# A change to a kernel

A Trainium2 kernel in raw Bass. Each change is traced through the code before it is run; then its result is given, and at the end why.

## The inputs

From the reference program:

~~~python
D_MODEL = 1024
BATCH = 1
SEQ = 256
DEPTH = 1
POOL_GROUPS = 4
POOL_WINDOWS = (2, 4, 8, 16)
POOL_GROUP_W = 128
POOL_W = POOL_GROUPS * POOL_GROUP_W
POOL_OUT_GROUP_W = D_MODEL // POOL_GROUPS
ATTN_HEADS = 16
HEAD_DIM = 64
ATTN_W = ATTN_HEADS * HEAD_DIM
Q_BLOCK = 128
N_BRANCH = 2
IN_W = POOL_W + 3 * ATTN_W + ATTN_HEADS + N_BRANCH * D_MODEL
PEER_HEADS = 8
N_KEYS = 128
N_EXPERTS = N_KEYS * N_KEYS
PEER_HALF = 128
PEER_KEY_DIM = 2 * PEER_HALF
PEER_TOPK = 16
TOK_CHUNK = 128
N_MOD = 6
EPS = 1e-6
NEG_INF = -1e30
DEPTH_2 = 2
N_A_LAYERS = DEPTH_2 // 2
N_B_LAYERS = DEPTH_2 - N_A_LAYERS
D_FF = 2816
RWKV_HEAD = 64
RWKV_HEADS = D_MODEL // RWKV_HEAD
LORA_DECAY = 64
LORA_AAA = 64
LORA_GATE = 160
RWKV_LN_EPS = 64e-5
N_SHIFT_MIX = 6
DIFF_HEAD = 64
DIFF_HEADS = D_MODEL // (2 * DIFF_HEAD)
DIFF_V_HEAD = 2 * DIFF_HEAD
NORM_EPS = 1e-6
SUBLN_EPS = 1e-5
_drawn_inputs = setup_inputs
def setup_inputs(seed=0):
    out = dict(first_inputs(seed))
    for name, value in second_inputs(seed + 1).items():
        if name != "x":
            out[name + "_2"] = value
    return out
def setup_inputs(seed=0):
    import zlib
    import numpy as np
    out = dict(_drawn_inputs(seed))
    spreads = {}
    factors = {'norm1_g': 3.675,
     'pool_scale': 4.824,
     'norm2_g': 8.656,
     'ffn_norm_2': 3.25,
     'mix_norm_2': 4.357,
     'rwkv_w1_2': 7.176,
     'rwkv_w2_2': 6.918,
     'rwkv_a0_2': 4.648,
     'rwkv_k_k_2': 64.0,
     'rwkv_k_a_2': 8.0,
     'rwkv_ln_g_2': 64.0,
     'rwkv_ln_b_2': 64.0,
     'kv_norm_2': 44.414,
     'k_norm_2': 52.389,
     'diff_q_norm_2': 64.0,
     'diff_subln_2': 64.0,
     'diff_lambda_2': 3.587}
    for name, (base, spread) in spreads.items():
        noise = np.random.default_rng([zlib.crc32(name.encode()), seed]).standard_normal(out[name].shape)
        drawn = base * np.exp(spread * noise) if base else spread * noise
        out[name] = __import__('jax').numpy.asarray(drawn.astype(out[name].dtype))
    for name, factor in factors.items():
        out[name] = (out[name] * factor).astype(out[name].dtype)
    return out
~~~

## The kernel

This version passes the check below. Parts that the changes do not touch are left out, as marked.

~~~python
import math
from contextlib import ExitStack
import concourse.bass as bass
from concourse import mybir
F32 = mybir.dt.float32
F32R = mybir.dt.float32r
U32 = mybir.dt.uint32
I32 = mybir.dt.int32
ALU = mybir.AluOpType
ACT = mybir.ActivationFunctionType
AXX = mybir.AxisListType.X
P = 128
D = 1024
T = 256
KT = D // P
TT = T // P
WRING = 3
SLOTW = 2048
# ... lines 19 to 21 left out
HEADS, DH = 16, 64
# ... lines 23 to 34 left out
BASE, NSLOTS = {}, 0
# ... lines 36 to 38 left out
def projection_number(n):
    return n - 33 * sum(n >= BASE[f"ffn{f}"] + 33 for f in range(4))
# ... lines 41 to 49 left out
        self.engine, self.done, self.count = engine, done, 0
# ... lines 51 to 56 left out
def build_program(nc, A, out):
    ctx = ExitStack()
    with ctx:
# ... lines 60 to 62 left out
        def S(name):
            if name not in sems:
                sems[name] = ctx.enter_context(nc.semaphore(name))
            return sems[name]
        w_raw = [sb(f"w_raw{i}", [P, SLOTW]) for i in range(WRING)]
        w_hi = [sb(f"w_hi{i}", [P, SLOTW], F32R) for i in range(WRING)]
        w_lo = [sb(f"w_lo{i}", [P, SLOTW], F32R) for i in range(WRING)]
# ... lines 70 to 77 left out
        ident = sb("ident", [P, P])
# ... lines 79 to 89 left out
        bank = [ctx.enter_context(nc.psum_tensor(f"bank{i}", [P, 512], F32)) for i in range(8)]
# ... lines 91 to 107 left out
        low16, low_far, up16, up_strict, up_incl = (wkv_masks[:, i, 0:DH] for i in range(5))
# ... lines 109 to 243 left out
            def upto(self, n):
                while self.next <= min(n, NSLOTS - 1):
                    m = self.next
                    split_hi(self.act, m, m % WRING, slot_landed(m))
                    self.next += 1
# ... lines 249 to 251 left out
            def upto(self, n):
                while self.next <= min(n, NSLOTS - 1):
                    split_lo(self.dve, self.next, self.next % WRING)
                    self.next += 1
# ... lines 256 to 267 left out
        def fresh_products(pe, b, wh, wl, hi, lo, mode, ready, late_low=None):
            hi_ready, lo_ready = ready
            def product(part, k, w, a, first, last):
                if mode == "F":
                    lhs, rhs = w[:, k, part * P:(part + 1) * P], a[:, k, :]
                else:
                    lhs, rhs = a[:, k, part * P:(part + 1) * P], w[:, k, :]
                return pe.matmul(b[:, part * CW:(part + 1) * CW], lhs, rhs, start=first, stop=last, skip_group_check=True)
# ... lines 276 to 291 left out
        def project(pe, n, hi, lo, mode, ready=None):
# ... lines 293 to 304 left out
            for part in range(2):
                for k in range(KT):
                    for m, (wp, ap) in enumerate(((wh, hi), (wh, lo), (wl, hi))):
                        if mode == "F":
                            lhs, rhs = wp[:, k, part * P:(part + 1) * P], ap[:, k, :]
                        else:
                            lhs, rhs = ap[:, k, part * P:(part + 1) * P], wp[:, k, :]
# ... lines 312 to 356 left out
        def norm_turn(pe, n):
            ready = norm_parts(n)
# ... lines 359 to 378 left out
        def norm_dve(dve, n, scale):
# ... lines 380 to 382 left out
            for kp in range(4):
# ... lines 384 to 389 left out
                for k in (2 * kp, 2 * kp + 1):
                    src = bank[4 + kp][:, (k % 2) * T:(k % 2 + 1) * T]
# ... lines 392 to 480 left out
        def ffn_pe(pe, f):
            base = BASE[f"ffn{f}"]
            norm = FFN_NORM[f]
            def gate_up(n, half, r, b, ready=None):
                pe.wait_ge(S("w_lo"), n + 1)
                wh, wl = (w[r][:, :].rearrange("p (k c) -> p k c", k=4) for w in (w_hi, w_lo))
                def product(j, tt, w, a, first, last):
                    k = 4 * half + j
                    return pe.matmul(bank[b + tt][:, :], a[:, k, tt * P:(tt + 1) * P], w[:, j, :],
                                     start=first and half == 0, stop=last and half == 1, skip_group_check=True)
# ... lines 491 to 528 left out
            def step(i):
# ... lines 530 to 599 left out
        def ffn_act(act, f, hi):
# ... lines 601 to 619 left out
            def step(i, split, b):
# ... lines 621 to 668 left out
        def ffn_dve(dve, f, lo):
# ... lines 670 to 692 left out
            def step(i, split, b, last=False):
# ... lines 694 to 739 left out
            if f == 0:
                dve.wait_ge(S("mix_squares"), 4 * ROOTS.index(3) + 2)
                first = mix_squares[:, 0:2, :]
# ... lines 743 to 755 left out
        def rows(v):
# ... lines 757 to 846 left out
        def mod_turn_pe(pe, b):
# ... lines 848 to 856 left out
            to = bank[0] if b == 0 else mod_bank[b]
# ... lines 858 to 885 left out
        def mod_columns(dve, b, g0, count, c0):
            dve.wait_ge(S("mod_turn"), MOD_TURN[f"tr{b}"])
            src = (bank[0] if b == 0 else mod_bank[b])[:, :].rearrange("p (j q) -> p j q", q=P)
# ... lines 889 to 924 left out
        def block1_pe(pe):
# ... lines 926 to 942 left out
            def scores(p):
# ... lines 944 to 953 left out
                for qt in range(TT):
                    n_keys = P * (qt + 1)
                    for e in range(2):
                        ch = slice(DH * e, DH * (e + 1))
# ... lines 958 to 980 left out
            def values(p):
# ... lines 982 to 984 left out
                for qt, j, kt in ((0, 0, 0), (1, 1, 0), (1, 2, 1)):
                    for e in range(2):
                        h, ch = 2 * p + e, slice(DH * e, DH * (e + 1))
# ... lines 988 to 1005 left out
        def forget_softplus(act):
# ... lines 1007 to 1020 left out
            act.activation(negf_hi[:, P:384], negf, ACT.Copy).then_inc(S("att_consts"), 1)
        def block1_gate_out(act, n):
            j = n - WIN
            if Q0 <= n < K0:
                b, free = evac_ready(act, n)
                act.activation(qT[:, 2 * j:2 * j + 2, :], b[:, :], ACT.Copy, scale=DH ** -0.5).then_inc(free, 1)
# ... lines 1027 to 1032 left out
        def block1_act(act, hi):
# ... lines 1034 to 1053 left out
            def copy_out(h):
# ... lines 1055 to 1057 left out
                act.activation(att_pT[:, h % 4, :], bank[4 + h % 2][:, 0:384], ACT.Copy).then_inc(S("att_pT"), 1)
            def y1_hi(kp):
                act.wait_ge(S("att_out"), 2 * kp + 2)
                act.activation(hh[:, 2 * kp:2 * kp + 2, :], hf[:, 2 * kp:2 * kp + 2, :], ACT.Copy).then_inc(S("y1_hi"), 1)
# ... lines 1062 to 1106 left out
        def pooled_gate(dve):
            dve.wait_ge(S(f"proj_free{projection_number(GB0 - 1) % 2}"), projection_number(GB0 - 1) // 2 + 1)
            dve.wait_ge(S(f"proj_free{projection_number(GB0 - 2) % 2}"), projection_number(GB0 - 2) // 2 + 1)
# ... lines 1110 to 1171 left out
        def pool_windows(dve, o):
            win = big[:, 7 * SLOTW:8 * SLOTW].rearrange("p (b g t) -> p b g t", b=2, g=4)
            src = upool
            for b, free in ((projection_number(U0) % 2, projection_number(U0) // 2 + 1),
                            (projection_number(U0 + 1) % 2, projection_number(U0 + 1) // 2 + 1)):
                dve.wait_ge(S(f"proj_free{b}"), free)
            for level in range(4):
                shift, dst = 1 << level, win[:, level % 2, :, :]
# ... lines 1180 to 1183 left out
                src = dst
# ... lines 1185 to 1200 left out
        def residual_gated(dve, lo, base, gate_bc):
            tmp = big[:, 0:2 * 512].rearrange("p (b a c) -> p b a c", b=2, a=TT)
            for j in range(4):
# ... lines 1204 to 1207 left out
                dve.tensor_tensor(tmp[:, j % 2], two, gate_bc[:, j * CW:(j + 1) * CW].unsqueeze(1)
                                  .to_broadcast([P, TT, CW]), ALU.mult).then_inc(free, 1)
                dve.wait_ge(free, projection_number(base + j) // 2 + 1)
                dve.tensor_tensor(part, part, tmp[:, j % 2], ALU.add).then_inc(S("x_ready"), 1)
        def residual_features(dve, lo, base):
            for j in range(4):
# ... lines 1214 to 1217 left out
                dve.wait_ge(free, projection_number(base + j) // 2 + 1)
# ... lines 1219 to 1266 left out
        def peer_pe(pe):
# ... lines 1268 to 1293 left out
            def query_piece(n, piece):
# ... lines 1295 to 1297 left out
                if piece == 0:
                    pe.wait_ge(S("w_lo"), n + 1)
                    pe.wait_ge(S(f"proj_free{number % 2}"), number // 2)
                part, pair = divmod(piece, KT // 2)
# ... lines 1302 to 1327 left out
        def keys_act(act):
            for g in range(4):
                act.wait_ge(S("keys_tr"), g + 1)
                act.activation(keysT[:, 4 * g:4 * g + 4, :], bank[4 + g][:, :], ACT.Copy).then_inc(S("keysT"), 1)
        def peer_act(act, hi):
# ... lines 1333 to 1338 left out
            def query_out(h):
# ... lines 1340 to 1342 left out
                act.activation(query[:, h % 2], b[:, :], ACT.Copy).then_inc(S("query"), 1)
# ... lines 1344 to 1572 left out
        RKV = BASE["rkv"]
# ... lines 1574 to 1577 left out
        rT, kkT, keyT, vT, sig, aT = fm(bigs(3)), fm(bigs(1)), fm(bigs(4)), fm(bigs(5)), fm(bigs(6)), fm(bigs(7))
# ... lines 1579 to 1586 left out
        CHUNK, CHUNKS = 64, T // 64
        chunk_mid = small[:, 0:KT * CHUNKS]
        carry = small[:, 32:32 + (CHUNKS - 1) * KT]
# ... lines 1590 to 1592 left out
        tok_bk = bigs(6).rearrange("p (b w c) -> p b w c", b=2, w=2)
        v_tok = w_raw[(RKV + 12) % WRING][:, :].rearrange("p (c n) -> p c n", c=CHUNKS)
        y_tok = hf[:, :, :].rearrange(flat)
# ... lines 1596 to 1598 left out
        spare = bigs(2).rearrange("p (m n) -> p m n", m=4)
        chain_flat = w_raw[(RKV + 13) % WRING][:, :].rearrange("p (m n) -> p m n", m=4)
        state = chain_flat[:, 3]
        def group(flat512, g):
            return flat512[:, g * T:(g + 1) * T]
        def wkv_matrices(c, g):
# ... lines 1605 to 1629 stand in the diff
                      head_rows[:, :]):
                o(pool.memset(m, 1.0))
            o.wait()
            def keep(m, pattern, base, mult, op):
# ... lines 1634 to 1654 left out
        def lora_loads(pool):
            pool.wait_ge(S("x_ready"), XREADY[2])
            for dst, src in ((lw1, A["rwkv_w1_2"][0].rearrange("(k p) c -> p k c", p=P)),
# ... lines 1658 to 1661 left out
                pool.dma_start(dst, src).then_inc(S("lora_w"), 16)
# ... lines 1663 to 1700 left out
        def rwkv_pe(pe):
            pe.wait_ge(S("square_sum"), 2)
            for k in (0, 1, 4, 5, 6, 7):
                if k >= 4 and k % 2 == 0:
                    pe.wait_ge(S("mix_squares"), 4 * ROOTS.index(3) + k // 2 + 1)
# ... lines 1706 to 1723 left out
            for m in range(3):
                pe.wait_ge(S("lora_act"), m + 1)
                for kp in range(4):
# ... lines 1727 to 1729 left out
                    for k in (2 * kp, 2 * kp + 1):
                        o_ = bank[4 + q % 2][:, (k % 2) * T:(k % 2 + 1) * T]
                        cols = slice(k * P, (k + 1) * P)
# ... lines 1733 to 1739 left out
            for n in range(RKV + 4, RKV + 8):
                project(pe, n, hh, hl, "F")
            for j in range(4):
                project(pe, RKV + 8 + j, hh, hl, "F", fresh(pe, "mix_hi", 5, 2, "mix_v") if j == 0 else None)
                if j == 0:
                    pe.wait_ge(S("masks"), 1)
                    pe.wait_ge(S("lora_out_read"), 12)
# ... lines 1747 to 1752 stand in the diff
                for k in (2 * kp, 2 * kp + 1):
                    for g in range(2):
                        ch = slice(g * DH, (g + 1) * DH)
# ... lines 1756 to 1782 stand in the diff
                        mm.then_inc(S("mix_turned"), 1)
            keep_warm(pe, 7)
# ... lines 1785 to 1884 stand in the diff
                    m = wkv_matrices(c, g)
                    pool.wait_ge(S("wkv_dt"), 2 * c + g + 1)
                    pool.tensor_tensor(m["T"].rearrange("p (j n) -> p j n", j=4), m["Dt"].rearrange("p (j n) -> p j n", j=4),
                                       ident64.unsqueeze(1).to_broadcast([P, 4, DH]), ALU.add).then_inc(S("wkv_t"), 1)
        def y_chunk(flat2048, c):
            return flat2048[:, c * 512:(c + 1) * 512].rearrange("p (g d) -> p g d", d=DH)
        def y_columns(stat32, c):
# ... lines 1892 to 1898 stand in the diff
            o.wait()
            dve.tensor_tensor(y_chunk(y_tok, c), y_chunk(y_tok, c),
                              y_columns(y_mean, c).unsqueeze(2).to_broadcast([P, KT, DH]), ALU.subtract)\
               .then_inc(S("y_centred"), 1)
        def y_square_act(act, c):
            act.wait_ge(S("y_centred"), c + 1)
            act.activation(bigs(2)[:, c * 512:(c + 1) * 512], y_tok[:, c * 512:(c + 1) * 512], ACT.Square)\
               .then_inc(S("y_square"), 1)
        def y_square_sum(dve, c):
            dve.wait_ge(S("y_square"), c + 1)
            return dve.tensor_reduce(y_columns(y_stat, c), y_chunk(bigs(2), c), AXX, ALU.add)
        def wkv_dve(dve):
            def heads(m):
# ... lines 1912 to 1953 stand in the diff
                xf_piece(act, 3, kp)
                act.activation(mix_squares[:, 2 * kp:2 * kp + 2, :], xf[:, 2 * kp:2 * kp + 2, :], ACT.Square)\
                   .then_inc(S("mix_squares"), 1)
            rms_root(act, 3)
            def mix_hi(i, position):
                act.wait_ge(S("mixed"), position - 1)
                act.wait_ge(S("slot_done"), RKV + 4 * i)
                act.activation(hh[:, :, :], mixed[(position - 1) % 2], ACT.Copy).then_inc(S("mix_hi"), 1)
            def mix_r_own(kp):
                act.wait_ge(S("norm_hf"), 8 + kp + 1)
                for k in (2 * kp, 2 * kp + 1):
                    a = act.activation(mixed[0][:, k, :], hf[:, k, :], ACT.Copy, scale=one_minus_mu[:, k:k + 1])
# ... lines 1966 to 1975 left out
            for j in range(4):
                hi.upto(RKV + j + 2)
                b, free = evac_ready(act, RKV + j)
                act.activation(rT[:, 2 * j:2 * j + 2, :], b[:, :], ACT.Copy).then_inc(free, 1)
# ... lines 1980 to 1982 left out
            act.activation(mid_a, bank[3][LORA:2 * LORA, 0:T], ACT.Copy).then_inc(S("lora_act"), 1)
# ... lines 1984 to 1987 left out
            for q in range(12):
# ... lines 1989 to 1992 left out
                for k in (2 * kp, 2 * kp + 1):
                    src = bank[4 + q % 2][:, (k % 2) * T:(k % 2 + 1) * T]
# ... lines 1995 to 2002 left out
            for j in range(4):
                hi.upto(RKV + 4 + j + 2)
                if j == 3:
                    act.wait_ge(S("mixed"), 5)
                    act.wait_ge(S("slot_done"), RKV + 8)
# ... lines 2008 to 2012 left out
                for k in (2 * j, 2 * j + 1):
                    src = b[:, (k % 2) * T:(k % 2 + 1) * T]
# ... lines 2015 to 2030 left out
            act.activation(carry, carry, ACT.Exp, scale=-DECAY)
            act.activation(hf[:, :, :], hf[:, :, :], ACT.Exp, scale=-DECAY).then_inc(S("decays"), 1)
            act.activation(sig, sig, ACT.Exp, scale=-DECAY).then_inc(S("decays"), 1)
            def values_out(j):
                b, free = evac_ready(act, RKV + 8 + j)
                act.activation(vT[:, 2 * j:2 * j + 2, :], b[:, :], ACT.Copy).then_inc(free, 1)
            hi.upto(RKV + 11)
            values_out(0)
            hi.upto(RKV + 12)
            values_out(1)
# ... lines 2041 to 2050 stand in the diff
            act.wait_ge(S("y_ms"), 1)
            act.activation(y_stat, y_stat, ACT.Sqrt).then_inc(S("y_root"), 1)
            for kp in range(4):
                act.wait_ge(S("mix_turned"), kp + 1)
                for k in (2 * kp, 2 * kp + 1):
# ... lines 2056 to 2058 left out
            for kp in range(4):
                act.wait_ge(S("mix_scaled"), kp + 1)
                act.activation(hh[:, 2 * kp:2 * kp + 2, :], scratch[:, 2 * kp:2 * kp + 2, :], ACT.Copy)\
                   .then_inc(S("mix_out_hi"), 1)
            hi.upto(BASE["rwkv_o"] + 5)
        def rwkv_dve(dve, lo, o):
# ... lines 2065 to 2082 left out
            def mix(position, m):
                to = mixed_g if position == 4 else mixed[(position - 1) % 2]
# ... lines 2085 to 2126 left out
            steps = carry.rearrange("p (c k) -> p c k", k=KT)
# ... lines 2128 to 2137 left out
            o(dve.tensor_tensor(keyT, keyT, scratch, ALU.mult))
            head_inverse_dve(dve, 0)
            o.wait()
            for k in range(KT):
                v = dve.scalar_tensor_tensor(out=scratch[:, k, :], in0=rT[:, k, :], scalar=col("r_k", k),
                                             in1=keyT[:, k, :], op0=ALU.mult, op1=ALU.mult)
            v.then_inc(S("bonus_rk"), 1)
            lo.upto(RKV + 11)
            head_scale_dve(dve, 0, kkT, 1.0)
            lo.upto(RKV + 12)
            dve.wait_ge(S("head_normed"), 4)
            o(dve.tensor_tensor(aT, aT, kkT, ALU.mult))
            dve.wait_ge(S("decays"), 1)
# ... lines 2151 to 2163 stand in the diff
                part = vT[:, 2 * kp:2 * kp + 2, :]
                dve.tensor_tensor(part, part, bank[4 + kp][:, :], ALU.mult).then_inc(S("bonus_v"), 1)
            wkv_dve(dve)
            for c in range(CHUNKS - 1):
                o(y_square_sum(dve, c))
            y_centre(dve, CHUNKS - 1)
            o(y_square_sum(dve, CHUNKS - 1))
# ... lines 2171 to 2175 left out
            for c in range(CHUNKS):
                dve.tensor_tensor(y_chunk(y_tok, c), y_chunk(y_tok, c),
# ... lines 2178 to 2193 left out
        def head_out(dve, n, values, j):
# ... lines 2195 to 2197 left out
            dve.wait_ge(free, projection_number(n) // 2 + 1)
# ... lines 2199 to 2281 left out
        def subln_rstd_pool(pool):
            o = pool_order[0]
            ss = o_ss.rearrange("p (a h) -> p a h", a=TT)
            for half in range(2):
# ... lines 2286 to 2289 left out
                pool.tensor_tensor(part, part, stat[:, 6:7].unsqueeze(1).to_broadcast([P, TT, 4]), ALU.pow).then_inc(S("o_ms"), 1)
        def diff_pe(pe):
# ... lines 2292 to 2311 left out
            def scores(h):
                for c in range(2):
                    if h >= 1:
                        pe.wait_ge(S("df_masked"), 2 * h - 1 + c)
                    ch = slice(DH * c, DH * (c + 1))
# ... lines 2317 to 2336 left out
            def turn_out_half(half):
                pe.wait_ge(S("mix_normed"), CHUNKS + 1 + half)
# ... lines 2339 to 2344 left out
            for h in range(DIFF_HEADS + 3):
# ... lines 2346 to 2349 left out
                if h == DIFF_HEADS + 2:
                    for b in range(2):
                        pe.wait_ge(S(f"proj_free{b}"), (projection_number(BASE["diff_o"]) + 1 - b) // 2)
# ... lines 2353 to 2359 left out
        def diff_act(act, hi):
# ... lines 2361 to 2381 left out
            def copy_out(h):
# ... lines 2383 to 2385 left out
                act.activation(df_pT[:, h % 2, :], bank[4 + h % 2][:, 0:384], ACT.Copy).then_inc(S("att_pT"), 1)
            def outputs(h):
# ... lines 2388 to 2390 left out
                for qt in range(TT):
                    src, inv = bank[6 + h % 2][:, qt * P:(qt + 1) * P], df_inv[:, h % 3, 0, qt:qt + 1]
# ... lines 2393 to 2408 left out
        def diff_dve(dve, lo, o):
# ... lines 2410 to 2470 left out
            def normalise(half):
                dve.wait_ge(S("o_ms"), half + 1)
                heads = slice(4 * half, 4 * half + 4)
# ... lines 2474 to 2489 left out
        def _(sp):
            for name, count in PHASES:
                if name.startswith("ffn"):
                    ffn_sp(sp, int(name[3]))
                elif name == "w_in":
                    front_sp(sp)
# ... lines 2496 to 2502 stand in the diff
                cols = slice(half * 512, (half + 1) * 512)
                sp.wait_ge(S("out_ready"), part + 1)
                sp.dma_start(out[0].rearrange("(a p) d -> p a d", p=P)[:, tt, cols], out_tok[:, tt, cols])\
                  .then_inc(S("stored"), 16)
            sp.wait_ge(S("stored"), 16 * 4)
        @block.gpsimd
        def _(pool):
# ... lines 2510 to 2525 left out
        def _(act):
# ... lines 2527 to 2538 left out
        def _(dve):
# ... lines 2540 to 2551 left out
        def _(pe):
# ... lines 2553 to 2581 left out
~~~

## The check

Each version is built for the chip and then run in the instruction-level simulator with its race detector on. The run must end, and the outputs must be finite and agree with the reference within bounds. A version can fail by a data race, a semaphore race, a deadlock, NaN or inf, wrong values, a read of memory that it has not written, or a refusal by the build. The simulator fills memory that was never written with NaN and refuses most reads of bytes that still belong to an earlier tile.

## Change 1, to the kernel above

~~~diff
--- before.py
+++ after.py
@@ -1605,25 +1605,45 @@
             t_inv, n_1, n_2, key_mix, key_out, beta_out = (group(kept[:, c % 2, m], g) for m in range(6))
             return dict(T=t_inv, N1=n_1, N2=n_2, K=key_mix, RK=key_out, RB=beta_out, D=group(spare[:, 0], g),
                         Dt=group(spare[:, 1], g), D2=group(spare[:, 2], g), D2t=group(spare[:, 3], g),
-                        N=group(spare[:, 0], g), E=group(chain_flat[:, 0], g), x=group(chain_flat[:, 1], g),
+                        D4=group(spare[:, 0], g), D4t=group(spare[:, 1], g), D8=group(spare[:, 2], g),
+                        N=group(spare[:, 2], g), E=group(chain_flat[:, 0], g), x=group(chain_flat[:, 1], g),
                         u=group(chain_flat[:, 2], g), S=group(state, g))
-        PREP, CHAIN = 7, 5
-        WKV = [("prep", 0, i) for i in range(PREP)]
-        for _c in range(CHUNKS):
-            for _i in range(PREP):
-                if _c + 1 < CHUNKS:
-                    WKV.append(("prep", _c + 1, _i))
-                if _i < CHAIN:
-                    WKV.append(("chain", _c, _i))
-        WKV_DVE = [(w, c, i) for w, c, i in WKV
-                   if (w == "prep" and i < 6) or (w == "chain" and (i in (2, 3) or (i == 4 and c < CHUNKS - 1)))]
-        WKV_ACT = [(w, c, i) for w, c, i in WKV
-                   if (w == "prep" and i > 0 and not (i == 4 and c == CHUNKS - 1)) or (w == "chain" and i in (0, 1, 4))]
-        def wkv_count(steps, step, g):
-            return 2 * steps.index(step) + g + 1
-        def wkv_last(steps, step, g):
-            earlier = [s for s in WKV[:WKV.index(step)] if s[0] == step[0] and s in steps]
-            return wkv_count(steps, earlier[-1], g) if earlier else 0
+        HALF = [slice(0, DH), slice(DH, P)]
+        SWAPPED = ("D", "Dt", "D2", "D2t", "D4", "D4t", "D8", "T", "E", "x")
+        WKV_TERMS = {"D": (("be", "al"), ("al", "be")), "K": (("ka", "al"),), "RB": (("be", "rh"),), "RK": (("ka", "rh"),),
+                     "D2": (("Dt", "D"), ("D", "Dt")), "D4": (("D2t", "D2"), ("D2", "D2t")), "D8": (("D4t", "D4"),),
+                     "T1": (("D2", "T"),), "T2": (("D4", "T"),), "T3": (("D8", "T"),), "N": (("T", "E"), ("E", "T")),
+                     "N2": (("N", "N1"),), "be": (("be", "I"),), "ka": (("ka", "I"),), "x": (("K", "v"), ("al", "S")),
+                     "u": (("T", "x"),), "u1": (("N1", "u"),), "u2": (("N2", "u"),),
+                     "S": (("be_tok", "u"), ("ka_tok", "v"), ("I", "S")), "y": (("RK", "v"), ("rh", "S"), ("RB", "u"))}
+        SUMMED = ("x", "S", "y")
+        def wkv_terms(step):
+            name, c = step
+            return [t for t in range(len(WKV_TERMS[name])) if not (name in SUMMED and "S" in WKV_TERMS[name][t] and c == 0)]
+        def wkv_tick(c, i):
+            return [([("N2", c), ("be", c + 1), ("K", c + 1)], [("D", c + 1)]),
+                    ([("D2", c + 1)], [("x", c)]),
+                    ([("D4", c + 1)], [("u", c)]),
+                    ([("T1", c + 1), ("u1", c), ("D8", c + 1)], []),
+                    ([("T2", c + 1), ("u2", c), ("ka", c + 1)], []),
+                    ([("T3", c + 1), ("S", c)], [("y", c)]),
+                    ([("RB", c + 1), ("RK", c + 1)], [("N", c + 1)])][i]
+        def wkv_live(step):
+            name, c = step
+            return 0 <= c < CHUNKS - (name in ("be", "ka", "S"))
+        def wkv_rounds(c, i):
+            straight, crossed = ([(step, t) for step in lane if wkv_live(step) for t in wkv_terms(step)]
+                                 for lane in wkv_tick(c, i))
+            return [[lane[r] for lane in (straight, crossed) if r < len(lane)] for r in range(max(len(straight), len(crossed)))]
+        WKV_PE = [(step, g) for c in range(-1, CHUNKS) for i in range(7) for g in range(2)
+                  for beside in wkv_rounds(c, i) for step, t in beside if t == wkv_terms(step)[-1]]
+        ON_ACT = ("N2", "be", "ka", "D2", "D4", "D8", "x", "u", "y", "N")
+        WKV_ACT = [(step, g) for step, g in WKV_PE if step[0] in ON_ACT]
+        WKV_DVE = [(part, g) for step, g in WKV_PE if step[0] not in ON_ACT
+                   for part in ([("D", step[1]), ("E", step[1])] if step[0] == "D" else [step])]
+        def wkv_count(order, name, c, g):
+            return order.index(((name, c), g)) + 1
+            return 2 * TICK[step] + g + 1
         def masks_pool(pool):
             o = pool_order[0]
             for m in (*raw_masks, head_pick[:, :, :], half_ones[:, :],
@@ -1747,6 +1767,22 @@
                     head_sums_pe(pe, 0, kk_squares)
                 if j == 1:
                     head_spread_pe(pe, 0)
+            def turn_values(c, ks):
+                for k in ks:
+                    for g in range(2):
+                        ch = slice(g * DH, (g + 1) * DH)
+                        mm = pe.matmul(bank[c][ch, k * DH:(k + 1) * DH], vT[ch, k, c * CHUNK:(c + 1) * CHUNK],
+                                       ident[ch, ch], start=True, stop=True)
+                return mm
+            third, fourth = (projection_number(RKV + 10 + j) % 2 for j in range(2))
+            pe.wait_ge(S(f"proj_free{third}"), (projection_number(RKV + 12) + 1 - third) // 2)
+            for c in (2, 3):
+                turn_values(c, range(KT - 2))
+            pe.wait_ge(S(f"proj_free{fourth}"), (projection_number(RKV + 12) + 1 - fourth) // 2)
+            for c in (2, 3):
+                turn_values(c, range(KT - 2, KT)).then_inc(S("v_turned"), 1)
+            for c in (0, 1):
+                turn_values(c, range(KT)).then_inc(S("v_turned"), 1)
             pe.wait_ge(S("bonus_rk"), 1)
             pe.wait_ge(S("head_normed"), 4)
             for kp in range(4):
@@ -1756,27 +1792,17 @@
                         mm = pe.matmul(bank[4 + kp][ch, (k % 2) * T:(k % 2 + 1) * T], ones[ch, 0:DH], scratch[ch, k, :],
                                        start=True, stop=True)
                 mm.then_inc(S("bonus_sum"), 1)
-            for b in range(2):
-                pe.wait_ge(S(f"proj_free{b}"), (projection_number(RKV + 12) + 1 - b) // 2)
-            for c in range(CHUNKS):
-                for k in range(KT):
-                    for g in range(2):
-                        ch = slice(g * DH, (g + 1) * DH)
-                        mm = pe.matmul(bank[c][ch, k * DH:(k + 1) * DH], vT[ch, k, c * CHUNK:(c + 1) * CHUNK],
-                                       ident[ch, ch], start=True, stop=True)
-                mm.then_inc(S("v_turned"), 1)
             pe.wait_ge(S("wkv_in"), 4)
             pe.wait_ge(S("v_tok"), CHUNKS)
-            pe.wait_ge(S("bonus_v"), 4)
             wkv_pe(pe)
-            pe.wait_ge(S("wkv_act"), wkv_count(WKV_ACT, ("chain", CHUNKS - 1, 4), 1))
+            pe.wait_ge(S("wkv_act"), wkv_count(WKV_ACT, "y", CHUNKS - 1, 1))
             keep_warm(pe, 14)
             for c in range(CHUNKS):
                 pe.wait_ge(S("mix_normed"), c + 1)
                 for k in range(KT):
                     for g in range(2):
-                        ch, col0 = slice(g * DH, (g + 1) * DH), (k % 2) * T + c * CHUNK
-                        mm = pe.matmul(bank[4 + k // 2][ch, col0:col0 + CHUNK],
+                        ch, to, col0 = HALF[1 - g], HALF[g], (k % 2) * T + c * CHUNK
+                        mm = pe.matmul(bank[4 + k // 2][to, col0:col0 + CHUNK],
                                        y_tok[ch, c * 512 + k * DH:c * 512 + (k + 1) * DH], ident[ch, ch],
                                        start=True, stop=True)
                     if c == CHUNKS - 1 and k % 2:
@@ -1785,100 +1811,145 @@
             for n in range(BASE["rwkv_o"], BASE["rwkv_o"] + 4):
                 project(pe, n, hh, hl, "F", fresh(pe, "mix_out_hi", 0, 2, "rwkv_y") if n == BASE["rwkv_o"] else None)
         def wkv_pe(pe):
-            for step in WKV:
-                what, c, i = step
-                tok = slice(c * CHUNK, (c + 1) * CHUNK)
-                for g in range(2):
-                    to_act, to_dve, chain_act, chain_dve = bank[4 * g:4 * g + 4]
-                    m = wkv_matrices(c, g)
-                    if wkv_last(WKV_DVE, step, g):
-                        pe.wait_ge(S("wkv_dve"), wkv_last(WKV_DVE, step, g))
-                    if wkv_last(WKV_ACT, step, g):
-                        pe.wait_ge(S("wkv_act"), wkv_last(WKV_ACT, step, g))
-                    if what == "prep" and i == 2:
-                        pe.wait_ge(S("wkv_t"), 2 * c + g + 1)
-                    if what == "chain" and i == 3:
-                        pe.wait_ge(S("wkv_act"), wkv_count(WKV_ACT, ("prep", c, 6), g))
-                    def tiles(name):
-                        if name in ("al", "be", "ka", "rh"):
-                            src = {"al": kkT, "be": aT, "ka": keyT, "rh": rT}[name]
-                            return lambda ch, j: src[ch, 4 * g + j, tok]
-                        if name == "v":
-                            return lambda ch, j: v_tok[ch, c, (4 * g + j) * DH:(4 * g + j + 1) * DH]
-                        if name in ("be_tok", "ka_tok"):
-                            w = ("be_tok", "ka_tok").index(name)
-                            return lambda ch, j: tok_bk[ch, c % 2, w, (4 * g + j) * DH:(4 * g + j + 1) * DH]
-                        if name == "I":
-                            return lambda ch, j: ident[ch, ch]
-                        return lambda ch, j: m[name][ch, j * DH:(j + 1) * DH]
-                    def product(to, side, *terms):
-                        for j in range(4):
-                            for t, (lhs, rhs) in enumerate(terms):
-                                for half in range(2):
-                                    ch = slice(half * DH, (half + 1) * DH)
-                                    mm = pe.matmul(to[ch, side * T + j * DH:side * T + (j + 1) * DH], tiles(lhs)(ch, j),
-                                                   tiles(rhs)(ch, j), start=(t == 0), stop=(t == len(terms) - 1))
-                        return mm
-                    if (what, i) == ("prep", 0):
-                        product(to_dve, 1, ("be", "al"))
-                        product(to_dve, 0, ("al", "be"))
-                        mm = product(to_act, 0, ("ka", "al"))
-                    elif (what, i) == ("prep", 1):
-                        product(to_act, 0, ("Dt", "D"))
-                        product(to_dve, 0, ("D", "Dt"))
-                        mm = product(to_dve, 1, ("be", "rh"))
-                    elif (what, i) == ("prep", 2):
-                        product(to_act, 0, ("D2t", "D2"))
-                        product(to_dve, 0, ("D2", "D2t"))
-                        mm = product(to_dve, 1, ("D2", "T"))
-                    elif (what, i) == ("prep", 3):
-                        product(to_act, 0, ("Dt", "D"))
-                        product(to_dve, 0, ("D", "T"))
-                        mm = product(to_dve, 1, ("ka", "rh"))
-                    elif (what, i) == ("prep", 4):
-                        mm = product(to_dve, 0, ("D2", "T"))
-                        if c < CHUNKS - 1:
-                            product(to_act, 0, ("be", "I"))
-                            mm = product(to_act, 1, ("ka", "I"))
-                    elif (what, i) == ("prep", 5):
-                        product(to_act, 0, ("T", "E"))
-                        mm = product(to_dve, 0, ("E", "T"))
-                    elif (what, i) == ("prep", 6):
-                        mm = product(to_act, 0, ("N", "N1"))
-                    elif (what, i) == ("chain", 0):
-                        mm = product(chain_act, 0, ("K", "v"), *([("al", "S")] if c else []))
-                    elif (what, i) == ("chain", 1):
-                        mm = product(chain_act, 0, ("T", "x"))
-                    elif (what, i) == ("chain", 2):
-                        mm = product(chain_dve, 0, ("N1", "u"))
-                    elif (what, i) == ("chain", 3):
-                        mm = product(chain_dve, 0, ("N2", "u"))
-                    else:
-                        if c < CHUNKS - 1:
-                            product(chain_dve, 1, ("be_tok", "u"), ("ka_tok", "v"), *([("I", "S")] if c else []))
-                        mm = product(chain_act, 0, ("RB", "u"), ("RK", "v"), *([("rh", "S")] if c else []))
-                    mm.then_inc(S("wkv_mm"), 1)
+            def ready(step, g):
+                name, c = step
+                def act(name, c):
+                    pe.wait_ge(S("wkv_act"), wkv_count(WKV_ACT, name, c, g))
+                def dve(name, c):
+                    pe.wait_ge(S("wkv_dve"), wkv_count(WKV_DVE, name, c, g))
+                if name == "D":
+                    if c == 0 and g == 1:
+                        pe.wait_ge(S("bonus_v"), 4)
+                    if c > 0:
+                        dve("E", c - 1)
+                elif name == "K":
+                    if c == 0 and g == 1:
+                        pe.wait_ge(S("bonus_v"), 4)
+                    if c > 0:
+                        dve("RB", c - 1)
+                elif name == "be":
+                    if c == 0 and g == 1:
+                        pe.wait_ge(S("bonus_v"), 4)
+                    if c > 0:
+                        act("ka", c - 1)
+                elif name == "N2":
+                    act("N", c)
+                elif name == "D2":
+                    dve("D", c)
+                    act(*(("be", c) if c < CHUNKS - 1 else ("N2", c - 1)))
+                elif name == "x":
+                    dve("K", c)
+                    act("N", c)
+                    if c > 0:
+                        dve("S", c - 1)
+                elif name == "D4":
+                    act("D2", c)
+                    pe.wait_ge(S("wkv_t"), 2 * c + g + 1)
+                elif name == "u":
+                    act("x", c)
+                    dve("T3", c)
+                elif name == "T1":
+                    act("D2", c)
+                    dve("K", c)
+                elif name == "u1":
+                    act("u", c)
+                    dve("RK", c)
+                elif name == "D8":
+                    act("D4", c)
+                elif name == "T2":
+                    act("D4", c)
+                    dve("T1", c)
+                elif name == "u2":
+                    act("N2", c)
+                    dve("u1", c)
+                elif name == "ka":
+                    act("D4", c)
+                elif name == "T3":
+                    act("D8", c)
+                    dve("T2", c)
+                elif name == "S":
+                    act("be", c)
+                    act("ka", c)
+                    dve("u2", c)
+                elif name == "y":
+                    dve("RK", c)
+                    dve("u2", c)
+                elif name == "RB":
+                    dve("T3", c)
+                elif name == "RK":
+                    if c > 1:
+                        dve("S", c - 2)
+                    if c > 0:
+                        dve("u2", c - 1)
+                else:
+                    dve("T3", c)
+                    dve("E", c)
+                    if c > 0:
+                        act("y", c - 1)
+            for c in range(-1, CHUNKS):
+                for i in range(7):
+                    for g in range(2):
+                        for beside in wkv_rounds(c, i):
+                            for step, t in beside:
+                                if t == 0:
+                                    ready(step, g)
+                            for j in range(4):
+                                for step, t in beside:
+                                    for half in range(2):
+                                        mm = wkv_product(pe, step, t, g, j, half)
+                                    if j == 3 and t == wkv_terms(step)[-1]:
+                                        mm.then_inc(S("wkv_mm"), 1)
+        WKV_BANK = {"D": 2, "K": 0, "RB": 0, "RK": 0, "T1": 0, "T2": 0, "T3": 0, "u1": 0, "u2": 0, "S": 0,
+                    "N2": 1, "be": 1, "ka": 1, "D2": 1, "D4": 1, "D8": 1, "x": 3, "u": 3, "y": 3, "N": 3}
+        SECOND = ("RK", "u1", "u2", "S", "be", "ka", "u")
+        def wkv_slot(name, g, t=0):
+            side = 1 if name in SECOND or (t == 1 and name not in SUMMED) else 0
+            return bank[4 * g + WKV_BANK[name]][:, side * T:(side + 1) * T]
+        def wkv_product(pe, step, t, g, j, half):
+            name, c = step
+            lhs, rhs = WKV_TERMS[name][t]
+            tok = slice(c * CHUNK, (c + 1) * CHUNK)
+            m = wkv_matrices(c, g)
+            crossing = WKV_BANK[name] >= 2
+            rows = HALF[1 - half if lhs in SWAPPED else half]
+            out_rows = HALF[half if (lhs in SWAPPED) == crossing else 1 - half]
+            def tile(name):
+                if name in ("al", "be", "ka", "rh"):
+                    return {"al": kkT, "be": aT, "ka": keyT, "rh": rT}[name][rows, 4 * g + j, tok]
+                if name == "v":
+                    return v_tok[rows, c, (4 * g + j) * DH:(4 * g + j + 1) * DH]
+                if name in ("be_tok", "ka_tok"):
+                    w = ("be_tok", "ka_tok").index(name)
+                    return tok_bk[rows, c % 2, w, (4 * g + j) * DH:(4 * g + j + 1) * DH]
+                if name == "I":
+                    return ident[rows, rows]
+                return m[name][rows, j * DH:(j + 1) * DH]
+            terms = wkv_terms(step) if name in SUMMED else [t]
+            return pe.matmul(wkv_slot(name, g, t)[out_rows, j * DH:(j + 1) * DH], tile(lhs), tile(rhs),
+                             start=(t == terms[0]), stop=(t == terms[-1]), skip_group_check=True)
         def wkv_act(act):
-            for step in WKV_ACT:
-                what, c, i = step
-                if step == ("chain", CHUNKS - 1, 4):
+            for step, g in WKV_ACT:
+                name, c = step
+                if step == ("y", CHUNKS - 1) and g == 0:
                     for earlier in range(CHUNKS - 1):
                         y_square_act(act, earlier)
                     load_root(act)
-                for g in range(2):
-                    to_act, chain_act = bank[4 * g], bank[4 * g + 2]
-                    m = wkv_matrices(c, g)
-                    act.wait_ge(S("wkv_mm"), wkv_count(WKV, step, g))
-                    if (what, i) == ("prep", 4):
-                        a = act.activation(tok_bk[:, c % 2, :, g * T:(g + 1) * T],
-                                           to_act[:, :].rearrange("p (w n) -> p w n", w=2), ACT.Copy)
-                    elif what == "prep":
-                        a = act.activation(m[{1: "D2", 2: "D", 3: "D2", 5: "N", 6: "N2"}[i]], to_act[:, 0:T], ACT.Copy)
-                    elif i == 4:
-                        a = act.activation(y_tok[:, c * 512 + g * T:c * 512 + (g + 1) * T], chain_act[:, 0:T], ACT.Copy)
-                    else:
-                        a = act.activation(m["x" if i == 0 else "u"], chain_act[:, 0:T], ACT.Copy)
-                    a.then_inc(S("wkv_act"), 1)
+                m = wkv_matrices(c, g)
+                act.wait_ge(S("wkv_mm"), wkv_count(WKV_PE, name, c, g))
+                both = bank[4 * g + WKV_BANK[name]][:, :].rearrange("p (w n) -> p w n", w=2)
+                if name in ("be", "ka"):
+                    a = act.activation(tok_bk[:, c % 2, ("be", "ka").index(name), g * T:(g + 1) * T], wkv_slot(name, g), ACT.Copy)
+                elif name in ("D2", "D4"):
+                    pair = slice(2, 4) if name == "D2" else slice(0, 2)
+                    a = act.activation(spare[:, pair, g * T:(g + 1) * T], both, ACT.Copy)
+                elif name == "N":
+                    act.activation(m["N"], wkv_slot("N", g, 0), ACT.Copy)
+                    a = act.activation(m["N1"], wkv_slot("N", g, 1), ACT.Copy)
+                elif name == "y":
+                    a = act.activation(y_tok[:, c * 512 + g * T:c * 512 + (g + 1) * T], wkv_slot("y", g), ACT.Copy)
+                else:
+                    a = act.activation(m[name], wkv_slot(name, g), ACT.Copy)
+                a.then_inc(S("wkv_act"), 1)
         def wkv_pool(pool):
             for c in range(CHUNKS):
                 for g in range(2):
@@ -1892,7 +1963,7 @@
             return stat32[:, c * KT:(c + 1) * KT]
         def y_centre(dve, c):
             o = dve_order[0]
-            dve.wait_ge(S("wkv_act"), wkv_count(WKV_ACT, ("chain", c, 4), 1))
+            dve.wait_ge(S("wkv_act"), wkv_count(WKV_ACT, "y", c, 1))
             o(dve.tensor_reduce(y_columns(y_stat, c), y_chunk(y_tok, c), AXX, ALU.add))
             o.wait()
             o(dve.tensor_scalar(y_columns(y_mean, c), y_columns(y_stat, c), 1.0 / DH, None, ALU.mult))
@@ -1912,42 +1983,36 @@
                 return m.rearrange("p (j n) -> p j n", j=4)
             def each(mask):
                 return mask.unsqueeze(1).to_broadcast([P, 4, DH])
-            for step in WKV_DVE:
-                what, c, i = step
-                if step == ("chain", CHUNKS - 1, 2):
+            for step, g in WKV_DVE:
+                name, c = step
+                if g == 0 and step == ("T1", 2):
                     y_centre(dve, 0)
+                if g == 0 and step == ("T1", 3):
                     y_centre(dve, 1)
-                if step == ("chain", CHUNKS - 1, 3):
+                if g == 0 and step == ("u1", CHUNKS - 1):
                     y_centre(dve, 2)
-                for g in range(2):
-                    to_act, to_dve, _, chain_dve = bank[4 * g:4 * g + 4]
-                    first, second = to_dve[:, 0:T], to_dve[:, T:2 * T]
-                    m = wkv_matrices(c, g)
-                    dve.wait_ge(S("wkv_mm"), wkv_count(WKV, step, g))
-                    if (what, i) == ("prep", 0):
-                        dve.tensor_tensor(heads(m["Dt"]), heads(second), each(up16), ALU.mult).then_inc(S("wkv_dt"), 1)
-                        dve.tensor_tensor(heads(m["D"]), heads(first), each(low16), ALU.mult)
-                        dve.tensor_tensor(heads(m["E"]), heads(first), each(low_far), ALU.mult)
-                        v = dve.tensor_tensor(heads(m["K"]), heads(to_act[:, 0:T]), each(up_strict), ALU.mult)
-                    elif (what, i) == ("prep", 1):
-                        dve.tensor_copy(m["D2t"], first)
-                        v = dve.tensor_tensor(heads(m["RB"]), heads(second), each(up_incl), ALU.mult)
-                    elif (what, i) == ("prep", 2):
-                        dve.tensor_copy(m["Dt"], first)
-                        v = dve.tensor_tensor(m["T"], m["T"], second, ALU.add)
-                    elif (what, i) == ("prep", 3):
-                        dve.tensor_tensor(m["T"], m["T"], first, ALU.add)
-                        v = dve.tensor_tensor(heads(m["RK"]), heads(second), each(up_incl), ALU.mult)
-                    elif (what, i) == ("prep", 4):
-                        v = dve.tensor_tensor(m["T"], m["T"], first, ALU.add)
-                    elif (what, i) == ("prep", 5):
-                        v = dve.tensor_copy(m["N1"], first)
-                    elif i in (2, 3):
-                        v = dve.tensor_tensor(m["u"], m["u"], chain_dve[:, 0:T], ALU.add)
+                m = wkv_matrices(c, g)
+                if name == "D":
+                    dve.wait_ge(S("wkv_mm"), wkv_count(WKV_PE, "D", c, g))
+                    dve.tensor_tensor(heads(m["Dt"]), heads(wkv_slot("D", g, 0)), each(up16), ALU.mult).then_inc(S("wkv_dt"), 1)
+                    v = dve.tensor_tensor(heads(m["D"]), heads(wkv_slot("D", g, 1)), each(low16), ALU.mult)
+                elif name == "E":
+                    if c == 0:
+                        dve.wait_ge(S("w_lo"), RKV + 14)
+                    v = dve.tensor_tensor(heads(m["E"]), heads(wkv_slot("D", g, 1)), each(low_far), ALU.mult)
+                else:
+                    dve.wait_ge(S("wkv_mm"), wkv_count(WKV_PE, name, c, g))
+                    product = wkv_slot(name, g)
+                    if name in ("K", "RB", "RK"):
+                        mask = up_strict if name == "K" else up_incl
+                        v = dve.tensor_tensor(heads(m[name]), heads(product), each(mask), ALU.mult)
+                    elif name == "S":
+                        after = carry[:, c * KT + 4 * g:c * KT + 4 * g + 4].unsqueeze(2).to_broadcast([P, 4, DH])
+                        v = dve.tensor_tensor(heads(m["S"]), heads(product), after, ALU.mult)
                     else:
-                        after = carry[:, c * KT + 4 * g:c * KT + 4 * g + 4].unsqueeze(2).to_broadcast([P, 4, DH])
-                        v = dve.tensor_tensor(heads(m["S"]), heads(chain_dve[:, T:2 * T]), after, ALU.mult)
-                    v.then_inc(S("wkv_dve"), 1)
+                        sum_ = m["T" if name[0] == "T" else "u"]
+                        v = dve.tensor_tensor(sum_, sum_, product, ALU.add)
+                v.then_inc(S("wkv_dve"), 1)
         def rwkv_act(act, hi):
             load_root(act)
             for kp in range(4):
@@ -2041,10 +2106,9 @@
             hi.upto(RKV + 13)
             values_out(2)
             values_out(3)
-            act.wait_ge(S("wkv_in"), 4)
-            act.wait_ge(S("w_lo"), RKV + 14)
-            for c in range(CHUNKS):
-                act.wait_ge(S("v_turned"), c + 1)
+            act.wait_ge(S("w_lo"), RKV + 13)
+            for i, c in enumerate((2, 3, 0, 1)):
+                act.wait_ge(S("v_turned"), i + 1)
                 act.activation(v_tok[:, c, :], bank[c][:, :], ACT.Copy).then_inc(S("v_tok"), 1)
             wkv_act(act)
             y_square_act(act, CHUNKS - 1)
@@ -2151,13 +2215,13 @@
             dve.tensor_tensor(keyT, keyT, growth, ALU.mult).then_inc(S("wkv_in"), 1)
             o.wait()
             dve.tensor_tensor(aT, aT, growth, ALU.mult).then_inc(S("wkv_in"), 1)
-            lo.upto(RKV + 13)
             dve.wait_ge(S("decays"), 2)
             dve.wait_ge(S("bonus_rk"), 1)
             dve.tensor_tensor(rT, rT, hf[:, :, :], ALU.mult).then_inc(S("wkv_in"), 1)
             dve.wait_ge(S("decays"), 3)
             dve.scalar_tensor_tensor(out=kkT, in0=kkT, scalar=-1.0, in1=sig, op0=ALU.mult, op1=ALU.mult)\
                .then_inc(S("wkv_in"), 1)
+            lo.upto(RKV + 13)
             dve.wait_ge(S("v_turned"), CHUNKS)
             for kp in range(4):
                 dve.wait_ge(S("bonus_sum"), kp + 1)
@@ -2496,7 +2560,7 @@
                 else:
                     for n in range(BASE[name], BASE[name] + count):
                         if n == RKV + 15:
-                            sp.wait_ge(S("wkv_mm"), 2 * len(WKV))
+                            sp.wait_ge(S("wkv_mm"), len(WKV_PE))
                         load_slot(sp, n, n % WRING, slot_source(n))
             for part in range(4):
                 half, tt = divmod(part, TT)
~~~

### Trace

1. The hunks in order.
 - `wkv_matrices`: adds D4 (`spare[:,0]`), D4t (`spare[:,1]`), D8 (`spare[:,2]`); N moves from `spare[:,0]` to `spare[:,2]`. New tables follow: `WKV_TERMS`, `wkv_tick`, `WKV_PE`, `WKV_ACT`, `WKV_DVE`, `wkv_count`.
 - `rwkv_pe`: `turn_values` comes before the bonus sums, on banks 0 to 3; the `bonus_v` wait leaves; the final turn of y swaps halves.
 - `wkv_pe`: rewritten with `ready`, banks 4g..4g+3, and swapped row halves.
 - `wkv_act`, `wkv_dve`, `y_centre`: rewritten to per-(step, g) counts on `wkv_mm`, `wkv_act`, `wkv_dve`.
 - `rwkv_act`: v_tok copies in order 2, 3, 0, 1, waiting for `w_lo` >= RKV+13 and `v_turned`.
 - `rwkv_dve`: `lo.upto(RKV + 13)` moves later.
 - `sp`: waits for `len(WKV_PE)`.

2. Name check. `wkv_count` has a second return, `2 * TICK[step] + g + 1`, with no printed TICK. The first return always leaves, so the line is dead. List comprehensions inside a function reach `wkv_rounds`, `wkv_live` and `wkv_terms` as closures. `SECOND` and `WKV_BANK` are set in the build before the blocks call them. This closes.

3. Counts. WKV_PE lists a (step, g) when the last term is reached, in the order c, i, g, round; `wkv_pe` increments at `j == 3 and t == wkv_terms(step)[-1]` in the same order. Within a round the issue at j=3 is straight, then crossed, as in the list. TensorE completes matmuls in program order, so a count means everything earlier is finished.

4. Rounds by hand. Tick (c,0): N2(c), be(c+1), K(c+1) straight, D(c+1) with two terms crossed. For c=-1: be(0), K(0); rounds [be,D t0], [K,D t1]. Tick 1: D2(c+1) with terms 0 and 1; x(c) beside it. Tick 6: RB, RK beside N t0, t1. At c=CHUNKS-1 be(4) is dead since `c < CHUNKS - name in (be,ka,S)`; K(4) is dead as 4 < 4 fails.

5. Rows. Storage is either straight (rows half = head half) or swapped. `rows = HALF[1-half if lhs in SWAPPED else half]`; out rows are the head half for uncrossed output of an unswapped lhs. Are names in SWAPPED exactly those stored swapped?
 - D: lhs al unswapped, bank 2 crossing, so out is HALF[1-half]: swapped. D, Dt, E swapped.
 - D2: lhs Dt swapped, bank 1, (True==False) so HALF[1-half]: swapped. D4, D8 likewise.
 - T1 = D2·T: bank 0, swapped lhs: swapped, matching T.
 - N: lhs T and E swapped, crossing, HALF[half]: straight. N and N1 are not in SWAPPED.
 - N2: lhs N, bank 1: straight. K, RB, RK: straight. x: lhs K, al, crossing: swapped. u: lhs T swapped, crossing: straight.
 - u1: N1·u straight. S: straight. y: RK, rh, RB unswapped, crossing: swapped. The final turn reads `HALF[1-g]` and writes `HALF[g]`, agreeing.
 - rhs rows: T·x both swapped; N·N1 both straight; x has K·v and al·S straight; D2·T both swapped; T·E both. All agree.

6. Elementwise partners of swapped storage. D is masked by `low16`, whose rows are taken over all P; the old code used the same masks for both halves, so both halves hold the same pattern. T = Dt + `ident64` over P rows is the same. S uses `carry[:, c*KT+...]`, straight, as before. y statistics are per row; y_tok's later multiply happens after centring per (row, k), and the swap is undone by the turn. The middle lines are left out, but `y_stat` is by column and partition alike.

7. Products. N terms: ("T","E") gives T^T E, ("E","T") gives E^T T; slots t0 to N, t1 to N1. Old: to_act ("T","E") to N, to_dve ("E","T") to N1. Equal. N2 = N^T N1, equal. D2: ("Dt","D") to D2, ("D","Dt") to D2t; `spare[:, 2:4]` gets both halves. Slot: t0 side 0, t1 side 1 (D2 not SUMMED). For D, t0 = ("be","al") side 0 read for Dt; t1 = ("al","be") side 1 for D and E. Equal to the old. D4: old t ("D2t","D2") to `D`, ("D2","D2t") to `Dt`. Equal; D8 = D4t^T D4. T1 = D2·T, T2 = D4·T, T3 = D8·T. Equal.

8. start flags in shared banks. `first_mm` clears bits over bank × quadrant. Accumulating groups are x, S, y only. For x, j=0: terms run in rounds, so term 0 is issued for all four j and both halves, then term 1 for all j. With `start=(t == terms[0])` true on every j, j=1's start clears j=0's bits in that bank and those rows. Then term 1 for j=0, with start false, meets clear bits and overwrites instead of adding. Is that so? j=0..3 of one half share `wkv_slot("x", g)` in bank 4g+3, the same quadrants. The order is: j=0 t0 (start), j=1 t0 (start: bits of the whole 2 KiB bank × quadrants cleared, then its own set), j=2, j=3. Only j=3's columns keep bits. Then t1: j=0, bits clear, overwrite. The loop nest `for beside ... for j ... for step, t in beside`, with one term of a sum to a round, does put j inside t.

9. Does c matter? For c=0, x has only ("K","v"), as `"S" in WKV_TERMS[name][t] and c == 0` drops the other. S(0) still has two terms, ("be_tok","u") and ("ka_tok","v"). So already S(0) holds only ka_tok·v for j=0..2, and be_tok·u is lost. y(0) has ("RK","v") and ("RB","u"): j=0..2 keep only RB·u. Nothing printed re-seeds or restores bits. Might matmuls beside each other alter it? T3 beside y writes bank 0, and its start=True also clears bank 0's bits, where S lives on side 1; T3 (single term) comes in round order before S, while y is in bank 3. In tick 5, rounds: lane straight = [T3, S t0, S t1(, S t2)], crossed = [y t0, ...]. Nothing sets x/S/y bits for j<3 again before the second term, except that a write by the other half concerns other quadrants.

10. In detail for y at c=0: [T3,y t0], [S t0,y t1], [S t1]. y t0 for j=0..3 each start; y t1 for j=0..3 not. Columns j·64 are disjoint, so after t0 only j=3's 64 columns are set on its rows. Result: heads j=0..2 of each group lose RK·v. The simulator follows the written-bits, so the values are finite and wrong. `skip_group_check=True` silences the check of groups.

11. Earlier failures? Bank conflicts in the scan: D(c) writes bank 2 after `dve("E", c-1)`; both readers are DVE, in order. Bank 0 of DVE: K waits `dve("RB", c-1)` and RK waits `dve("S", c-2)` and `dve("u2", c-1)`. RB(c+1) is issued after S(c) in bank 0 with `dve("T3", c)` only: may PE write RB(c+1) in bank 0 while DVE reads S(c) in the same bank? WKV_DVE order places T3(c+1), then S(c). RB(c+1) in tick 6 waits T3(c+1) only (`c` there is the step's own), so S(c) by DVE may be reading bank 4g side 1 while RB writes side 0. PE issues g=0 tick 5, g=1 tick 5, then tick 6 g=0. `ready` for S(c), g=1 waits `dve("u2", c)` only. DVE has T3 g=0, S g=0, T3 g=1, S g=1; RB g=1 waits T3 g=1 and can run as S g=1 is read.

12. Does that overlap arise? For g=1, tick 5's S(c) ends, then PE does tick 6 g=0: RB, RK with N(c+1) needing `dve("T3", c+1)`, `dve("E", c+1)` and `act("y", c)`, g=0, likely all past. That is 4·2·4 = 32 small matmuls, at about 25 ns or more each, before g=1's RB; a VectorE 256-column PSUM read takes several hundred ns. S for g=0 meets RB g=0 only after tick 5 of g=1, whose T3 waits `dve("T2", c+1)`. So a same-bank overlap is possible by timing, with RK g=1 waiting `dve("u2", c)` and `dve("S", c-1)`, neither S(c). T1(c+1), u1(c) also share bank 0: u1 waits `act("u", c)`; T2 waits T1 but not u1, so PE T2 may write bank 0 while DVE reads u1. The pattern is deliberate, and whether the detector reports PE-write against DVE-read in disjoint columns of a bank is not shown in the printed code. The Trainium skill calls it a PSUM collision on silicon.

13. v_tok and the early banks: banks 0 to 3 `turn_values` before `bonus_sum`; wkv_pe's g=1 starts wait `bonus_v` >= 4 for banks 4 to 7 in D, K, be; D2 to D8 follow. Bank 7 (x) comes later than these. For g=0, bank 0 is freed by `v_tok`. E waits `w_lo` >= RKV+14 before writing `chain_flat`. This closes.

14. Weighing. The zero-region fault of steps 8 to 10 is certain on every schedule: partial sums of x, S and y are overwritten. The same-bank overlap of steps 11 and 12 depends on timing and on how strictly banks are policed; if bank conflicts are caught, they would come first. The certain fault would show as finite, wrong output. Forecast: wrong values, with a PSUM bank conflict as the second possibility.

Verdict before the run: it gives wrong values (chance of passing: 6 in 100).

### Result

The version failed with a data race.

~~~text
PsumBankConflict: PSUM bank conflict (core 0): PE WRITE(bank1) and the earlier Activation READ(bank1) both use PSUM bank 1, partitions 0-31, and nothing orders them: the earlier instruction is Activation instruction #668 and engine PE is only synchronized with Activation instructions through #667.
Prior Instruction I-4285 : ACT Activation wait:S[wkv_mm]>=12 out=[dt.float32@big_set+5120:[[16384, 128], [1, 256]]] in=[dt.float32@bank1_set:[[512, 128], [1, 256]], 0, 1, 0] func=ActivationFunctionType.Copy  update:S[wkv_act]++1
Current Instruction I-12734 :  PE Matmult wait:S[wkv_act]>=5 out=[dt.float32@bank1_set+256:[[512, 64], [1, 64]]] in=[dt.float32@ident_set:[[128, 64], [1, 64]], dt.float32@big_set+8192:[[16384, 64], [1, 64]]] start_tensor_calc=True stop_tensor_calc=True tile_size=(64, 64) tile_position=(0, 0) 
~~~

## Trying a fix

The later access is a PE write at `bank1_set+256` with `ident` as lhs. It waits for `wkv_act` >= 5. The earlier one is ACT instruction #668, which waits for `wkv_mm` >= 12 and reads columns 0 to 255 of bank 1. In `WKV_PE`, entry 12 is D8 of chunk 0, g=0. Entry 5 of `WKV_ACT` is D4, so the write is ka, whose new `ready` branch asks only `act("D4", c)`. The D8 copy is entry 7 of `WKV_ACT`. Disjoint columns do not help, since the conflict goes by bank. Here each product can first wait for the reader of the preceding product in its bank. N2/be, T1/u1, T3/S and S/RB have the same slip, so one rule by `WKV_BANK` serves better than a wait on ka. Step 8's fault also needs mending: each head's sum must finish before the next head's start clears the bits.

~~~diff
--- before.py
+++ after.py
@@ -1633,5 +1633,6 @@
             return 0 <= c < CHUNKS - (name in ("be", "ka", "S"))
         def wkv_rounds(c, i):
-            straight, crossed = ([(step, t) for step in lane if wkv_live(step) for t in wkv_terms(step)]
+            straight, crossed = ([(step, t) for step in lane if wkv_live(step)
+                                  for t in (wkv_terms(step)[-1:] if step[0] in SUMMED else wkv_terms(step))]
                                  for lane in wkv_tick(c, i))
             return [[lane[r] for lane in (straight, crossed) if r < len(lane)] for r in range(max(len(straight), len(crossed)))]
@@ -1818,4 +1819,12 @@
                 def dve(name, c):
                     pe.wait_ge(S("wkv_dve"), wkv_count(WKV_DVE, name, c, g))
+                before = [s for s, side in WKV_PE[:WKV_PE.index((step, g))]
+                          if side == g and WKV_BANK[s[0]] == WKV_BANK[name]]
+                if before:
+                    last, chunk = before[-1]
+                    if last in ON_ACT:
+                        act(last, chunk)
+                    else:
+                        dve("E" if last == "D" else last, chunk)
                 if name == "D":
                     if c == 0 and g == 1:
@@ -1892,10 +1901,11 @@
                         for beside in wkv_rounds(c, i):
                             for step, t in beside:
-                                if t == 0:
+                                if t == 0 or step[0] in SUMMED:
                                     ready(step, g)
                             for j in range(4):
                                 for step, t in beside:
-                                    for half in range(2):
-                                        mm = wkv_product(pe, step, t, g, j, half)
+                                    for term in (wkv_terms(step) if step[0] in SUMMED else [t]):
+                                        for half in range(2):
+                                            mm = wkv_product(pe, step, term, g, j, half)
                                     if j == 3 and t == wkv_terms(step)[-1]:
                                         mm.then_inc(S("wkv_mm"), 1)
~~~

Every bank of the chain has readers on one engine only, so waiting for the count of the preceding product's reader orders all earlier reads there. Those readers depend only on products already issued, and no round holds two products of one bank, so no deadlock should arise. The x, S and y sums of one j now run through before the next j's start. `WKV_PE` and the loop share `wkv_rounds`, so the counts agree. The remaining risk is a fault in left-out lines or in the swapped halves. Chance of passing: 77 in 100.

The patched version passed the check.

The run confirms that the waits by `WKV_BANK` remove the conflict, and that grouped sums agree with the reference; it was not run on a chip. No run tested grouping alone. The forecast's "depend only on products already issued" is too narrow: E of chunk 0 also waits for `w_lo` >= RKV + 14. The fix's "with `ident` as lhs" is also false: `WKV_TERMS` gives ka as `(("ka", "I"),)`, so `keyT` (`big_set+8192`) is lhs and `ident` is rhs. The write is still ka. The patch cures the fault and gives up S terms beside y terms, and the second term of x beside the second term of D2. The dead `TICK` return should go too.

## Why change 1 failed

The deciding rule, from the message and the Trainium skill's PSUM page alike, is that a bank × quadrant is shared whatever the columns. Before the change, `wkv_last` made each prep or chain step wait for the last earlier readers of its kind, and the two kinds had separate banks. On a chip the pair would do harm too if the two overlap: that page gives `PSUM_COLLISION` and wrong reads.

The trace in hindsight. Step 11 scanned only banks 2 and 0 for conflicts. Bank 1 went unvisited there, and it fails at c=-1, tick 4, before the first accumulating groups of two terms, S(0) and y(0). Step 11 also let K's `dve("RB", c-1)` pass, though RK(c-1) is read later from bank 0. Its statement that S(c) waits for `dve("u2", c)` only leaves out `act("be", c)` and `act("ka", c)`; neither orders S behind the read of T3.

Step 12 left open "whether the detector reports PE-write against DVE-read in disjoint columns" and argued from durations. The result counts a bank conflict as a data race between accesses that "nothing orders", so timing decides nothing. Its "The pattern is deliberate" has no support in the code. Step 14 then ranked the faults by certainty. Step 10's "y t1" is t2 at c=0.

The start-flag fault of steps 8 to 10 follows from the PSUM page, but its values were never run: the failing run stopped before them, and the patched version finishes the sums of one j before the next j's start. The overlaps of steps 11 and 12 are real by the code, and the patched version orders them by the wait on the last product in the bank.

To carry over. When products are re-packed into shared PSUM banks under per-product waits, list for every bank and quadrant each reader's completion against what the next write there is ordered after, whatever its columns, and do not weigh durations.
